# A change to a kernel

A Trainium2 kernel in raw Bass. Each change is traced through the code before it is run; then its result is given, and at the end why.

## The inputs

From the reference program:

~~~python
D_MODEL = 1024
BATCH = 1
SEQ = 128
DEPTH = 1
DEC_BATCH = 1
DEC_SEQ = 2048
PAST_LEN = 128
GRID_W = 64
D_MIX = D_MODEL
D_RNN = D_MIX // 2
D_HY = D_MIX - D_RNN
N_RNN_HEADS = 8
RNN_HEAD_DIM = D_RNN // N_RNN_HEADS
RG_CONV_W = 4
RG_C = 8.0
HY_CONV_W = 3
HY_ORDER = 2
HY_BANDS = 16
HY_EMB = 1 + 2 * HY_BANDS
HY_FH = 64
HY_DECAY_TARGET = 1e-2
HY_DECAY_PCT_SHORT = 0.3
HY_DECAY_PCT_LONG = 1.5
D_FF = ((8 * D_MODEL // 3 + 127) // 128) * 128
FFN_CONV_W = 3
D_IN = 2 * D_RNN + 3 * D_HY
N_MOD = 6
EPS = 1e-6
kernel_name = 'hymba_rglru_hyena_prefix_dit_step'
~~~

The reference program's inputs, by name, type and shape:

~~~text
x_prompt: float32 [1, 128, 1024]
x_sample: float32 [1, 2048, 1024]
state_rglru: float32 [1, 1, 2, 512]
c: float32 [1, 1024]
c_ctx: float32 [1024]
w_ada: float32 [1, 1024, 6144]
b_ada: float32 [1, 6144]
g_norm1: float32 [1, 1024]
g_norm2: float32 [1, 1024]
w_in: float32 [1, 1024, 2560]
rg_conv_w: float32 [1, 4, 512]
rg_conv_b: float32 [1, 512]
rg_gate_w: float32 [1, 2, 2, 8, 64, 64]
rg_gate_b: float32 [1, 2, 2, 512]
rg_a: float32 [1, 2, 512]
hy_conv_w: float32 [1, 3, 1536]
hy_conv_b: float32 [1, 1536]
hf_w1: float32 [1, 33, 64]
hf_b1: float32 [1, 64]
hf_w2: float32 [1, 64, 64]
hf_b2: float32 [1, 64]
hf_w3: float32 [1, 64, 2048]
hf_freq: float32 [1, 2, 64]
hy_bias: float32 [1, 2, 512]
g_rnn_out: float32 [1, 512]
g_hy_out: float32 [1, 512]
w_out: float32 [1, 1024, 1024]
w_up: float32 [1, 1024, 5632]
ffn_conv_w: float32 [1, 3, 3, 2816]
ffn_conv_b: float32 [1, 2816]
w_down: float32 [1, 2816, 1024]
g_final: float32 [1024]
~~~

## The kernel

This version passes the check below. Parts that the changes do not touch are left out, as marked.

~~~python
import math
from contextlib import ExitStack
import numpy as np
import concourse.bass as bass
from concourse import mybir
from concourse.alu_op_type import AluOpType as ALU
F32 = mybir.dt.float32
F32R = mybir.dt.float32r
ACT = mybir.ActivationFunctionType
P = 128
D_MODEL = 1024
KM = D_MODEL // P
SEQ_LAT, SEQ_CTX = 2048, 128
T = SEQ_LAT + SEQ_CTX
# ... lines 15 to 17 left out
CT = D_RNN // P
D_FF = 2816
KF = D_FF // P
HY_BANDS = 16
HY_EMB = 1 + 2 * HY_BANDS
HY_FH = 64
N_MOD = 6
# ... lines 25 to 27 left out
N_IN = 5 * CT
TILE_BLOCKS = [(0, 4), (4, 4), (8, 4), (12, 3), (15, 2)]
TOKEN_BLOCKS = [(first * P, count * P) for first, count in TILE_BLOCKS]
NB = len(TOKEN_BLOCKS)
CTX_AT = SEQ_LAT
TT = T // P
POS_LAT, POS_CTX = 2 * SEQ_LAT, 2 * SEQ_CTX
POS = POS_LAT + POS_CTX
POS_HALF = POS // 2
# ... lines 37 to 48 left out
ADA_EARLY = 2 * D_MODEL
LATE_TILES = N_MOD * KM - ADA_EARLY // P
LATE_PER_TURN = LATE_TILES // (2 * CT)
# ... lines 52 to 59 left out
    def __init__(self, engine, sem, start=0):
        self.engine, self.sem, self.start, self.n = engine, sem, start, 0
# ... lines 62 to 80 left out
def weight_split(nc, pool, wb, n, u, first=False, free=None):
# ... lines 82 to 88 left out
ADA_CHUNKS, MLP_SLOTS = ADA_EARLY // 512, 4
# ... lines 90 to 92 left out
def in_proj(nc, sem, d, keep):
    with ExitStack() as ctx:
        def sb(name, shape, dt=F32):
            return ctx.enter_context(nc.sbuf_tensor(name, shape, dt))
# ... lines 97 to 110 left out
        with ExitStack() as lent:
            def borrowed(name, shape):
                return lent.enter_context(nc.sbuf_tensor(name, shape, F32))
            wada = borrowed("wada", [P, ADA_CHUNKS, KM, 512])
            ada_rows = borrowed("ada_rows_early", [P, 2, 512])[:, 0]
            feats, hidden = borrowed("feats", [P, POS_HALF]), borrowed("hidden", [P, POS_HALF])
# ... lines 117 to 152 left out
        params, ident, mod, act_c = (keep[q] for q in ("params", "ident", "mod", "act_c"))
# ... lines 154 to 170 left out
        flat = [(layer, b - lag * layer) for b in range(npos + lag) for layer in range(2) if 0 <= b - lag * layer < npos]
# ... lines 172 to 186 left out
        with nc.Block() as block:
            @block.sync
            def _(sp):
# ... lines 190 to 195 left out
                def store(n):
# ... lines 197 to 199 left out
                def load_row(t):
                    if t >= 8:
                        before = next(b for b, (first, count) in enumerate(TILE_BLOCKS) if t - 8 < first + count)
# ... lines 203 to 271 left out
            def _(act):
# ... lines 273 to 365 left out
                def evict_first(i):
                    u, b = FIRST_UNITS[i]
                    s, w = TOKEN_BLOCKS[b]
                    bank = banks[:, i % NB]
# ... lines 370 to 430 left out
            def _(dve):
# ... lines 432 to 545 left out
                def mean(b):
# ... lines 547 to 549 left out
                    nc.vector.tensor_scalar(at, at, 1.0 / D_MODEL, EPS, ALU.mult, ALU.add).then_inc(mean_ready, 1)
# ... lines 551 to 623 left out
            def _(pool):
# ... lines 625 to 655 left out
                pool.wait_ge(wb["ready"], N_IN)
# ... lines 657 to 660 left out
            def _(pe):
# ... lines 662 to 670 left out
                def mlp(n):
                    layer, b = flat[n]
                    s, w = POS_BLOCKS[b]
                    if layer == 1:
                        pe.wait_ge(sine_done, flat.index((0, b)) + 1)
# ... lines 676 to 769 left out
def interleave(*lists):
    keyed = [((i + 0.5) / len(x), n, i) for n, x in enumerate(lists) for i in range(len(x))]
    return [lists[n][i] for _, n, i in sorted(keyed)]
def moved(stages, *names):
    out = []
    for stage, j in stages:
        out.append((stage, j))
        if stage in names:
            out.append((stage + "_send", j))
            if j >= 2:
                out.append((stage + "_fetch", j - 2))
            if j == 7:
                out += [(stage + "_fetch", 6), (stage + "_fetch", 7)]
    return out
def one_ahead(producer, consumer):
    return [(producer, 0)] + [x for j in range(8) for x in ((producer, j + 1), (consumer, j)) if x[1] < 8]
def numbered(stage, *which):
    return [(stage, j) for j in which]
CONV_FIRST = (numbered("turn_rows", 0, 1) + numbered("first", 0, 1) + numbered("turn_rows", 2) + numbered("first", 2, 3)
# ... lines 789 to 813 stand in the diff
def hyena(nc, sem, d, keep, finished):
    with ExitStack() as ctx:
        def sb(name, shape, dt=F32):
            return ctx.enter_context(nc.sbuf_tensor(name, shape, dt))
        hidden, decay, w3, f_first_t = (keep[q] for q in ("hidden", "decay", "w3", "f_first_t"))
        first_t, second_t = sb("first_table", [P, 2, P]), sb("second_table", [P, 32, P])
        back1_t, back2_t = sb("back1_table", [P, 32, P]), sb("back2_table", [P, 64])
        ctx_fwd, ctx_inv = sb("ctx_forward_table", [P, 2, 2, P]), sb("ctx_back_table", [P, 2, P])
        v = sb("hy_v", [P, T])
        z = sb("hy_z", [P, T])
        gates = sb("hy_gates", [P, T])
# ... lines 825 to 831 stand in the diff
        f_sent = sb("f_sent", [P, 4, 4, P])
        f_spectrum = sb("f_spectrum", [P, 32, P])
        f_re, f_im = sb("filter_re", [P, 32, P]), sb("filter_im", [P, 32, P])
        ctx_rows, ctx_y, ctx_tmp = sb("ctx_rows", [P, P]), sb("ctx_y", [P, 2, P]), sb("ctx_tmp", [P, 2, P])
        ctx_taps, ctx_f = sb("ctx_taps", [P, 2, P]), sb("ctx_f", [P, 3, P])
        wada, ada_rows = sb("wada_late", [P, 2, KM, P]), sb("ada_rows", [P, P])
        conv_bank = ctx.enter_context(nc.psum_tensor("conv_bank", [P, 4, 512], F32))
        filter_bank = ctx.enter_context(nc.psum_tensor("filter_bank", [P, 3, 512], F32))
        ctx_bank = ctx.enter_context(nc.psum_tensor("ctx_bank", [P, 512], F32)).rearrange("p (r c) -> p r c", r=2)
        ada_sums, ada_turned = ctx_bank[:, 1, 0:P], ctx_bank[:, 1, P:P + 2]
        ada_loaded = [sem("late_ada_loaded0"), sem("late_ada_loaded1")]
        mm = {q: sem(f"{q}_mm") for q in BATCHES}
        out = {q: sem(f"{q}_out") for q in BATCHES}
        sent_done = [sem(f"hy_sent{i}_done") for i in range(4)]
        f_sent_done = [sem(f"f_sent{i}_done") for i in range(4)]
        spectrum_loaded, pairs_loaded, f_spectrum_loaded = (sem(q) for q in (
# ... lines 848 to 850 left out
        v_loaded, gates_loaded, z_stored = sem("hy_v_loaded"), sem("hy_gates_loaded"), sem("hy_z_stored")
# ... lines 852 to 854 left out
        biased, ctx_step, ctx_biased, ctx_copied = (sem(q) for q in ("hy_biased", "ctx_step", "ctx_biased", "ctx_copied"))
        params, ident = keep["params"], keep["ident"]
        hb0 = PARAMS["hy_b"][0]
        def each_turn(engine, batch, both=True):
            for stage, j in FILTER_ONCE:
                batch(stage, j, 0, 0, None, 0)
            for stage, j in SEND_FIRST:
                batch(stage, j, 0, 0, 0, 1)
            for stage, j in FILTER_SECOND + [("ctx_filter", 0)]:
                batch(stage, j, 0, 0, None, 0)
            for turn in range(2 * CT):
                ct, order = divmod(turn, 2)
# ... lines 867 to 884 stand in the diff
                    sp.dma_start(gates[:], d["pre"][ct + (1 + order) * CT]).then_inc(gates_loaded, 16)
                def wait_for_turn(turn):
                    sp.wait_ge(out["back2"], turn * 4 + 8)
                    sp.wait_ge(out["ctx_back"], turn + 2)
# ... lines 889 to 931 stand in the diff
                for dst, src in ((ctx_fwd, "ctx_forward_table"), (ctx_inv, "ctx_back_table"),
# ... lines 933 to 940 stand in the diff
                sp.wait_ge(z_stored, 16 * CT)
            @block.tensor
            def _(pe):
                def batch(stage, j, ct, order, turn, f_turn):
                    if (stage, j) in CONV_CHAIN:
                        at = CONV_CHAIN.index((stage, j))
# ... lines 947 to 953 stand in the diff
                        at = FILTER_CHAIN.index((stage, j))
                        bank = filter_bank[:, at % 3]
                        before, jb = FILTER_CHAIN[at - 3 if at >= 3 else 21 + at]
                        if at >= 3:
                            pe.wait_ge(out[before], f_turn * 8 + (jb + 1))
                            if before == "f_second":
                                pe.wait_ge(re_ready, f_turn * 9 + (jb + 2))
                        elif turn is not None:
                            pe.wait_ge(out[before], f_turn * 8 + (jb - 7))
                            if before == "f_second":
                                pe.wait_ge(re_ready, f_turn * 9 + (jb - 7))
                    four = lambda t: t.rearrange("p (q c) -> p q c", q=4)
                    if stage == "turn_rows":
                        if order == 0:
                            pe.wait_ge(v_loaded, ct * 16 + 16)
                        else:
                            pe.wait_ge(out["back2"], turn * 4 + j // 2 + 3)
                        for q in range(4):
                            last = pe.transpose(four(bank)[:, q], (v, z)[order][:, 4 * j + q:SEQ_LAT:16], ident[:])
                    elif stage == "first":
                        pe.wait_ge(out["turn_rows"], turn * 4 + j // 2 + 1)
                        if j == 0:
                            pe.wait_ge(first_loaded, 16)
                        last = pe.matmul(bank, first_t[:, j % 2], rows[:, j // 2 * 4:j // 2 * 4 + 4]
                                         .rearrange("p s c -> p (s c)"), start=True, stop=True)
                    elif stage == "second":
                        if j == 0:
                            pe.wait_ge(spectrum_loaded, turn * 128 + 128)
                        for q in range(4):
                            g = 4 * j + q
                            last = pe.matmul(four(bank)[:, q], second_t[:, g], spectrum[:, g], start=True, stop=True)
                    elif stage == "back1":
                        pe.wait_ge(slots_ready, turn * 8 + j + 1)
                        if turn == 0 and j == 0:
# ... lines 988 to 999 stand in the diff
                            pe.wait_ge(w3_loaded, f_ct(order, turn, ct) * 16)
                        for q in range(4):
                            rt = 4 * j + q
                            last = pe.matmul(four(bank)[:, q], hidden[:, rt * P:rt * P + P],
                                             w3[:, f_order(order, turn)], start=True, stop=True)
                    elif stage == "f_first":
                        pe.wait_ge(out["taps"], f_turn * 8 + j + 1)
                        last = pe.matmul(bank, f_first_t[:], taps[:, j % 2].rearrange("p q c -> p (q c)"),
                                         start=True, stop=True)
                    elif stage == "f_second":
                        if j == 0:
                            pe.wait_ge(f_spectrum_loaded, f_turn * 128 + 128)
# ... lines 1012 to 1016 left out
                    elif stage == "ctx_turn":
                        if order == 0:
                            pe.wait_ge(v_loaded, ct * 16 + 16)
                        else:
                            pe.wait_ge(out["ctx_back"], turn + 1)
                        pe.wait_ge(out["ctx_filter"], turn + 1)
                        last = pe.transpose(ctx_bank[:, 0, :P], (v, z)[order][:, CTX_AT:T], ident[:])
                    elif stage == "ctx_forward":
                        pe.wait_ge(out["ctx_turn"], turn + 1)
                        pe.wait_ge(out["ctx_taps"], taps_done(turn))
# ... lines 1027 to 1029 left out
                    elif stage == "ctx_back":
                        pe.wait_ge(out["ctx_forward"], turn + 1)
                        pe.wait_ge(out["ctx_taps"], turn + 1)
                        pe.wait_ge(out["ada_turn"], turn * LATE_PER_TURN + LATE_PER_TURN)
# ... lines 1034 to 1036 left out
                    elif stage == "ctx_taps":
                        if turn is not None:
                            pe.wait_ge(out["ctx_turn"], turn + 1)
# ... lines 1040 to 1043 left out
                    elif stage == "ctx_filter":
                        pe.wait_ge(out["ctx_taps"], f_turn + 1)
# ... lines 1046 to 1053 left out
                    elif stage == "ada":
                        pe.wait_ge(ada_loaded[j % 2], turn * 32 + (j // 2 * 16 + 16))
                        if j == 0:
                            pe.wait_ge(out["ctx_forward"], turn + 1)
                        else:
                            pe.wait_ge(out["ada_turn"], turn * LATE_PER_TURN + j)
# ... lines 1060 to 1064 left out
                    elif stage == "ada_turn":
                        pe.wait_ge(out["ada"], turn * LATE_PER_TURN + j + 1)
# ... lines 1067 to 1069 left out
                    last.then_inc(mm[stage], 1)
                each_turn(pe, batch)
            @block.scalar
            def _(act):
                def batch(stage, j, ct, order, turn, f_turn):
                    at = CONV_CHAIN.index((stage, j)) if (stage, j) in CONV_CHAIN else 0
                    bank = conv_bank[:, at % 4, :]
                    filtered = filter_bank[:, FILTER_CHAIN.index((stage, j)) % 3] if (stage, j) in FILTER_CHAIN else None
                    if stage == "turn_rows":
                        act.wait_ge(mm[stage], turn * 4 + j + 1)
                        if j == 2:
                            act.wait_ge(out["back2"], turn * 4 + 4)
                        nc.scalar.activation(rows[:, 4 * j:4 * j + 4].rearrange("p q c -> p (q c)"), bank,
                                             ACT.Copy).then_inc(out[stage], 1)
                    elif stage == "first":
                        act.wait_ge(mm[stage], turn * 8 + j + 1)
                        if sends_before(stage, j, turn, f_turn):
                            act.wait_ge(sent_done[j % 4], sends_before(stage, j, turn, f_turn) * 16)
                        nc.scalar.activation(sent[:, j % 4].rearrange("p q c -> p (q c)"), bank,
                                             ACT.Copy).then_inc(out[stage], 1)
                    elif stage == "f_first":
                        act.wait_ge(mm[stage], f_turn * 8 + j + 1)
                        if sends_before(stage, j, turn, f_turn):
                            act.wait_ge(f_sent_done[j % 4], sends_before(stage, j, turn, f_turn) * 16)
                        nc.scalar.activation(f_sent[:, j % 4].rearrange("p q c -> p (q c)"), filtered,
                                             ACT.Copy).then_inc(out[stage], 1)
                    elif stage == "second":
                        act.wait_ge(mm[stage], turn * 8 + j + 1)
                        if j == 0:
                            act.wait_ge(out["back2"], turn * 4 + 4)
                        if j >= 2:
                            act.wait_ge(slots_ready, turn * 8 + j - 1)
                        to = swapped[:, j % 2].rearrange("p q c -> p (q c)")
                        nc.scalar.activation(to[0:64], bank[64:128], ACT.Copy)
# ... lines 1104 to 1111 stand in the diff
                        to = f_re[:, 4 * j:4 * j + 4].rearrange("p q c -> p (q c)")
                        nc.scalar.activation(to[0:64], filtered[0:64], ACT.Copy)
                        last = nc.scalar.activation(to[64:128], filtered[0:64], ACT.Copy).then_inc(re_ready, 1)
                        if j == 0:
                            act.wait_ge(re_ready, f_turn * 9 + 1)
                            nc.scalar.activation(f_re[96:97, 0], filtered[96:97, 0:P], ACT.Copy).then_inc(re_ready, 1)
                    elif stage == "ctx_turn":
                        act.wait_ge(mm[stage], turn + 1)
                        nc.scalar.activation(ctx_rows[:], ctx_bank[:, 0, :P], ACT.Copy).then_inc(out[stage], 1)
                    elif stage == "ctx_filter":
                        act.wait_ge(mm[stage], f_turn + 1)
# ... lines 1123 to 1125 left out
                        act.wait_ge(ctx_copied, f_turn * 2 + 1)
                        nc.scalar.activation(ctx_f[0:1, 2], ctx_f[0:1, 1], ACT.Copy).then_inc(ctx_copied, 1)
                        act.wait_ge(ctx_copied, f_turn * 2 + 2)
                        nc.scalar.activation(ctx_f[0:1, 1], ctx_f[0:1, 1], ACT.Copy, scale=0.0).then_inc(out[stage], 1)
                    elif stage == "ada":
                        act.wait_ge(mm[stage], turn * LATE_PER_TURN + j + 1)
# ... lines 1132 to 1137 stand in the diff
                pool.sem_inc(out["back2"], 4)
                for name in finished:
                    pool.sem_clear(name)
                def batch(stage, j, ct, order, turn, f_turn):
                    if stage == "second":
                        if j == 0:
                            pool.wait_ge(out["f_second"], turn * 8 + 8)
                        pool.wait_ge(swap_ready, turn * 8 + j + 1)
                        nc.gpsimd.tensor_tensor(swapped[:, j % 2], swapped[:, j % 2], f_im[:, 4 * j:4 * j + 4],
                                                ALU.mult).then_inc(cross_ready, 1)
# ... lines 1148 to 1153 stand in the diff
                        nc.gpsimd.tensor_tensor(view(z[:, :SEQ_LAT]), gated[:, j % 2].rearrange("p (m b) -> p m b", b=8),
                                                view(gates[:, :SEQ_LAT]), ALU.mult).then_inc(out[stage], 1)
                each_turn(pool, batch)
            @block.vector
            def _(dve):
                def batch(stage, j, ct, order, turn, f_turn):
                    at = CONV_CHAIN.index((stage, j)) if (stage, j) in CONV_CHAIN else 0
                    bank = conv_bank[:, at % 4, :]
# ... lines 1162 to 1168 stand in the diff
                        nc.vector.tensor_tensor(flat4(spectrum[:, 4 * j:4 * j + 4]), bank, flat4(f_re[:, 4 * j:4 * j + 4]),
                                                ALU.mult).then_inc(out[stage], 1)
                        dve.wait_ge(out[stage], turn * 8 + j + 1)
                        dve.wait_ge(cross_ready, turn * 8 + j + 1)
                        nc.vector.tensor_tensor(spectrum[:, 4 * j:4 * j + 4], spectrum[:, 4 * j:4 * j + 4],
                                                swapped[:, j % 2], ALU.add).then_inc(slots_ready, 1)
                    elif stage == "back2":
                        dve.wait_ge(mm[stage], turn * 4 + j + 1)
                        if j >= 2:
                            dve.wait_ge(out[stage], turn * 4 + j + 3)
                        nc.vector.scalar_tensor_tensor(
                            out=gated[:, j % 2].rearrange("p (m b) -> p m b", b=8),
                            in0=(v, z)[order][:, :SEQ_LAT].rearrange("p (m b) -> p m b", b=32)[:, :, 8 * j:8 * j + 8], scalar=bias,
                            in1=bank.rearrange("p (b m) -> p m b", b=8), op0=ALU.mult, op1=ALU.add).then_inc(biased, 1)
                    elif stage == "taps":
                        if j == 0 and f_ct(order, turn, ct):
                            dve.wait_ge(decay_loaded, f_ct(order, turn, ct) * 16)
                        dve.wait_ge(mm[stage], f_turn * 8 + j + 1)
                        if j >= 2:
                            dve.wait_ge(mm["f_first"], f_turn * 8 + j - 1)
                        nc.vector.tensor_tensor(flat4(taps[:, j % 2]), filtered, flat4(decay[:, 4 * j:4 * j + 4]),
                                                ALU.mult).then_inc(out[stage], 1)
                    elif stage == "f_second":
                        if j == 0:
                            dve.wait_ge(re_ready, f_turn * 9 + 2)
                        dve.wait_ge(mm[stage], f_turn * 8 + j + 1)
# ... lines 1195 to 1197 left out
                        if j == 0:
                            last.then_inc(im_step, 1)
                            dve.wait_ge(im_step, f_turn * 2 + 1)
                            nc.vector.memset(f_im[32:33, 0], 0.0)
                            nc.vector.memset(f_im[96:97, 0], 0.0).then_inc(im_step, 1)
                            dve.wait_ge(im_step, f_turn * 2 + 2)
# ... lines 1204 to 1206 left out
                    elif stage == "ctx_taps":
                        dve.wait_ge(mm[stage], f_turn + 1)
                        nc.vector.tensor_tensor(flat4(ctx_taps[:]), ctx_bank[:, 1, 0:2 * P], flat4(decay[:, 32:34]),
                                                ALU.mult).then_inc(out[stage], 1)
                    elif stage == "ctx_forward":
                        dve.wait_ge(mm[stage], turn + 1)
# ... lines 1213 to 1222 left out
                    elif stage == "ctx_back":
                        dve.wait_ge(mm[stage], turn + 1)
                        dve.wait_ge(gates_loaded, turn * 16 + 16)
# ... lines 1226 to 1231 stand in the diff
                        dve.wait_ge(mm[stage], turn * LATE_PER_TURN + j + 1)
                        late = bass.ds(turn * LATE_PER_TURN + (ADA_EARLY // P + j), 1)
                        nc.vector.tensor_scalar(keep["mod"][:, late, :], ada_turned.unsqueeze(1),
                                                params[:, bass.ds(turn * LATE_PER_TURN + (PARAMS["ada_b"][0] + ADA_EARLY // P + j), 1)],
                                                None, ALU.add).then_inc(out[stage], 1)
                dve.sem_inc(out["ctx_back"], 1)
                each_turn(dve, batch)
                dve.wait_ge(out["ada_turn"], LATE_TILES)
# ... lines 1240 to 1255 left out
        last = pe.matmul(bank[:, n * P:n * P + P], column(n).broadcast_to([P, P]), ident[:], start=True, stop=True)
    return last
def out_and_up(nc, sem, d, keep, finished):
    pitch = GRID_W + 2
    with ExitStack() as ctx:
        def sb(name, shape, dt=F32):
            return ctx.enter_context(nc.sbuf_tensor(name, shape, dt))
# ... lines 1263 to 1268 left out
        xn = sb("normed", [P, 4, KM, P])
        columns_o, columns_x = sb("out_columns", [P, 2, 2]), sb("up_columns", [P, 1])
        banks = ctx.enter_context(nc.psum_tensor("out_up_banks", [P, 8, 512], F32))
# ... lines 1272 to 1287 left out
        flat = h[:, :2 * row].rearrange("p (s n) -> p s n", n=row)
# ... lines 1289 to 1309 left out
        params, mod, ident, ones = (keep[q] for q in ("params", "mod", "ident", "ones"))
        shift, scale = mod[:, SHIFT2:SHIFT2 + KM, :], keep["scale2"]
        go0, fw0, fb0 = PARAMS["go"][0], PARAMS["ffn_w"][0], PARAMS["ffn_b"][0]
        taps = [(dy, dx) for dy in range(3) for dx in range(3)]
# ... lines 1314 to 1322 left out
        def normed(t):
# ... lines 1324 to 1331 left out
        with nc.Block() as block:
            @block.sync
            def _(sp):
# ... lines 1335 to 1349 left out
                def store_x(t):
                    sp.wait_ge(added, t + 1)
                    sp.dma_start(d["x1"][t], x[:, t % 3]).then_inc(x_stored[t % 3], 16)
                def store_xn(t):
# ... lines 1354 to 1359 left out
                    sp.dma_start(d["normed"][t], xn[:, xn_slot(t)]).then_inc(xn_stored[t % 2], 16)
                def load_xn(t):
# ... lines 1362 to 1372 left out
                    sp.dma_start(reloaded(t), d["normed"][t]).then_inc(xn_loaded[n % 4], 16)
# ... lines 1374 to 1400 left out
                with sp.Fori(1, KF) as f:
# ... lines 1402 to 1405 left out
                    sp.dma_start(d["hidden_ff"][f - 1], h[:]).then_inc(h_stored, 16)
                sp.wait_ge(h_ready, KF)
                sp.dma_start(d["hidden_ff"][KF - 1], h[:]).then_inc(h_stored, 16)
                sp.wait_ge(h_stored, 16 * (KF + 1))
# ... lines 1410 to 1412 left out
            def _(act):
# ... lines 1414 to 1446 left out
                def scale_x(t):
                    act.wait_ge(x_rstd, t + 1)
                    nc.scalar.activation(flat[:, t % 2], x[:, t % 3], ACT.Copy, scale=columns_x[:]).then_inc(x_scaled, 1)
# ... lines 1450 to 1460 left out
                def high(t, again=False):
# ... lines 1462 to 1469 left out
                    nc.scalar.activation(in_tile(xh_first, xh_rest, t), normed(t), ACT.Copy).then_inc(hi_ready, 1)
                def tile(f):
                    for b in range(NB):
                        act.wait_ge(wb["block_done"], block_count(f, GATE, b))
                        start = UP_BLOCKS[b][0] * P
                        for at, width, m in block_parts(b):
                            bank = factor_bank[:, 1] if isinstance(f, int) and b == 0 else gate_bank[:, b % 2]
# ... lines 1477 to 1554 left out
            def _(pe):
# ... lines 1556 to 1572 left out
                def accumulate(t, which_half, n):
                    a = 4 * t + 2 * which_half + n
                    if a >= 5:
                        before, i = divmod(a - 5, 4)
# ... lines 1577 to 1646 left out
            def _(dve):
# ... lines 1648 to 1675 left out
                def residual(t):
# ... lines 1677 to 1680 left out
                    nc.vector.tensor_tensor(x[:, t % 3], x[:, t % 3], flat[:, t % 2], ALU.add).then_inc(added, 1)
# ... lines 1682 to 1767 left out
def ffn_down(nc, sem, d, keep):
    with ExitStack() as ctx:
        def sb(name, shape, dt=F32):
            return ctx.enter_context(nc.sbuf_tensor(name, shape, dt))
# ... lines 1772 to 1779 left out
        banks = ctx.enter_context(nc.psum_tensor("down_banks", [P, 8, 512], F32))
# ... lines 1781 to 1789 left out
        params, mod, ident = keep["params"], keep["mod"], keep["ident"]
# ... lines 1791 to 1810 left out
        with nc.Block() as block:
            @block.sync
            def _(sp):
                def load_h(n):
# ... lines 1815 to 1817 left out
                    for to, at, w in tokens(g):
                        sp.dma_start(h[:, n % 3, to:to + w], d["hidden_ff"][k][:, at:at + w]).then_inc(h_loaded[n % 3], 16)
# ... lines 1820 to 1823 left out
                def load_x(i):
                    if i >= 4:
                        sp.wait_ge(stored[i % 4], 16 * (i // 4))
                    sp.dma_start(x[:, i % 4], d["x1"][DOWN_ORDER[i]]).then_inc(x_loaded[i % 4], 16)
                def store(i):
# ... lines 1829 to 1833 left out
                sp.wait_ge(w_ready, KF)
# ... lines 1835 to 1850 left out
            def _(pe):
                pair = banks.rearrange("p (s n) c -> p s (n c)", n=2)
                spread_columns(pe, pair[:, 3], lambda i: mod[:, GATE2 + i, CTX:CTX + 1], ident, KM).then_inc(spread, 1)
                spread_columns(pe, pair[:, 2], lambda i: params[:, gf0 + i:gf0 + i + 1], ident, KM).then_inc(spread, 1)
                for n, (g, k) in enumerate(steps):
# ... lines 1856 to 1879 left out
                    if g == 0 and k == 0:
                        pe.wait_ge(copied, 4)
                        spread_columns(pe, pair[:, 3], lambda i: mod[:, GATE2 + i, LAT:LAT + 1], ident, KM).then_inc(spread, 1)
# ... lines 1883 to 1918 left out
            def _(dve):
# ... lines 1920 to 1946 left out
                def rstd(i):
                    dve.wait_ge(squared, i + 1)
                    nc.vector.tensor_scalar(column[:], column[:], 1.0 / D_MODEL, EPS, ALU.mult, ALU.add).then_inc(mean_ready, 1)
# ... lines 1950 to 1977 left out
def latent_tables():
    b = np.arange(64)
    first, filter_first = np.zeros((32, 4, 2, 32, 2, 2)), np.zeros((64, 2, 32, 2, 2))
# ... lines 1981 to 1987 left out
    second = np.zeros((32, 2, 64, 2, 64))
    back1 = np.zeros((32, 2, 64, 2, 64))
    for k in range(1, 32):
        w = unit_root(b * k, 4096)[:, None] * unit_root(np.outer(b, b), 64)
        second[k, 0, :, 0], second[k, 1, :, 0], second[k, 0, :, 1], second[k, 1, :, 1] = w.real, -w.imag, w.imag, w.real
        w = w.T
        back1[k, 0, :, 0], back1[k, 1, :, 0], back1[k, 1, :, 1], back1[k, 0, :, 1] = w.real, w.imag, w.real, -w.imag
    w = unit_root(32 * b, 4096)[:, None] * unit_root(np.outer(b, np.arange(32)), 64)
    second[0, 1, :, 0, :32], second[0, 1, :, 1, :32] = w.real, w.imag
    back1[0, 0, :32, 1], back1[0, 1, :32, 1] = 2 * w.real.T, 2 * w.imag.T
    second[0, 0, :, 0, 32], second[0, 0, :, 1, 32] = 1, (-1.0) ** b
    back1[0, 0, 32, 0], back1[0, 1, 32, 0] = 1, (-1.0) ** b
    w = unit_root(np.outer(b, np.arange(1, 32)), 64)
    second[0, 0, :, 0, 33:], second[0, 0, :, 1, 33:] = w.real, w.imag
# ... lines 2002 to 2009 stand in the diff
        re = 2 * np.cos(2 * np.pi * a * k / 64) if k else np.ones(32)
# ... lines 2011 to 2017 stand in the diff
    n, k = np.arange(256), np.arange(128)
    w = unit_root(np.outer(n, k), 256)
    re, im = w.real.copy(), w.imag.copy()
    im[:, 0] = (-1.0) ** n
    forward = np.stack([re, im], 1).reshape(2, P, 2, P)
    back_re, back_im = 2 * w.real.T[:, :P] / 256, 2 * w.imag.T[:, :P] / 256
# ... lines 2024 to 2046 left out
def build(nc, d):
    with ExitStack() as ctx:
# ... lines 2049 to 2054 left out
        keep = {name: ctx.enter_context(nc.sbuf_tensor(name, shape, F32)) for name, shape in (
# ... lines 2056 to 2059 left out
        keep["filled"] = ctx.enter_context(nc.semaphore("filled"))
        home_life = ExitStack()
        for name, shape in (("home", [P, 2 * POS]), ("w3", [P, 2, P]), ("f_first_t", [P, P])):
            keep[name] = home_life.enter_context(nc.sbuf_tensor(name, shape, F32))
# ... lines 2064 to 2082 left out
def units(w, order=None):
# ... lines 2084 to 2086 left out
def layout(x_prompt, x_sample, state_rglru, c, c_ctx, w_ada, b_ada, g_norm1, g_norm2, w_in, rg_conv_w, rg_conv_b,
# ... lines 2088 to 2103 left out
    first, filter_first, second, back1, back2 = latent_tables()
    ctx_forward, ctx_back = context_tables()
    feats, decay = filter_tables()
    up = units(w_up[0])
    arrays = {
# ... lines 2109 to 2111 left out
        "w_ada": w_ada[0][:, :ADA_EARLY].reshape(KM, P, -1, 512).transpose(2, 1, 0, 3),
        "w_ada_late": w_ada[0][:, ADA_EARLY:].reshape(KM, P, LATE_TILES, P).transpose(2, 1, 0, 3),
        "w_in": units(w_in[0], order_in),
        "gate_w": rg_gate_w[0].reshape(4, CT, 2, 64, 64).transpose(1, 2, 3, 0, 4),
        "mlp_w1": hf_w1[0], "mlp_w2": hf_w2[0],
        "mlp_w3": hf_w3[0].reshape(64, 2, 2, CT, P).transpose(3, 2, 0, 1, 4).reshape(CT, P, 2, P),
        "w_out": w_out[0].reshape(KM, P, D_MODEL),
        "w_up": np.stack([up[KF:], up[:KF]], 1).reshape(-1, P, KM, P),
        "w_down": w_down[0].reshape(KF, P, D_MODEL),
        "ident": np.eye(P, dtype=f32), "feats": feats, "decay": decay,
        "first_table": first.astype(f32), "filter_first_table": filter_first.astype(f32), "second_table": second.astype(f32), "back1_table": back1.astype(f32),
        "back2_table": back2.astype(f32), "ctx_forward_table": ctx_forward.astype(f32),
# ... lines 2124 to 2130 stand in the diff
    from concourse.bass_utils import run_bass_kernel_spmd
    nc = bacc.Bacc("TRN2", target_bir_lowering=False, num_devices=1, dynamic_dma_scratch_size=4096)
    arrays = layout(**{name: np.asarray(a) for name, a in inputs.items()})
    d = {name: nc.dram_tensor(name + "_in", list(a.shape), F32, kind="ExternalInput").ap() for name, a in arrays.items()}
    d.update({name: nc.dram_tensor(name + "_dram", shape, F32, kind="Internal").ap() for name, shape in SCRATCH.items()})
# ... lines 2136 to 2139 left out
    y = r.results[0]["y_out"].reshape(T, D_MODEL)
    states = r.results[0]["states_out"].transpose(2, 1, 0).reshape(1, 1, 2, D_RNN)
    return (np.ascontiguousarray(y[SEQ_LAT:])[None], np.ascontiguousarray(y[:SEQ_LAT])[None],
            np.ascontiguousarray(states))
~~~

## The check

Each version is built for the chip and then run in the instruction-level simulator with its race detector on. The run must end, and the outputs must be finite and agree with the reference within bounds. A version can fail by a data race, a semaphore race, a deadlock, NaN or inf, wrong values, a read of memory that it has not written, or a refusal by the build. The simulator fills memory that was never written with NaN and refuses most reads of bytes that still belong to an earlier tile.

## Change 1, to the kernel above

~~~diff
--- before.py
+++ after.py
@@ -789,25 +789,27 @@
               + numbered("turn_rows", 3) + numbered("first", 4, 5, 6, 7))
 CONV_MIDDLE = (numbered("second", 0, 1, 2, 3) + [x for j in range(4) for x in (("back1", j), ("second", j + 4))]
                + numbered("back1", 4, 5, 6, 7))
-CONV_LAST = numbered("back2", 0, 1, 2, 3)
+CONV_LAST = (numbered("turn_pairs", 0, 1, 2, 3) + numbered("back2", 0) + numbered("turn_pairs", 4, 5) + numbered("back2", 1)
+             + numbered("turn_pairs", 6, 7) + numbered("back2", 2, 3))
 FILTER_FIRST, FILTER_SECOND = one_ahead("taps", "f_first"), numbered("f_second", *range(8))
 CONV_CHAIN = CONV_FIRST + CONV_MIDDLE + CONV_LAST
 FILTER_CHAIN = FILTER_FIRST + FILTER_SECOND
-BATCHES = {"turn_rows": 4, "first": 8, "second": 8, "back1": 8, "back2": 4, "taps": 8, "f_first": 8, "f_second": 8,
+BATCHES = {"turn_rows": 4, "first": 8, "second": 8, "back1": 8, "turn_pairs": 8, "back2": 4, "taps": 8, "f_first": 8, "f_second": 8,
            "ctx_turn": 1, "ctx_forward": 1, "ctx_back": 1, "ctx_taps": 1, "ctx_filter": 1,
            "ada": LATE_PER_TURN, "ada_turn": LATE_PER_TURN}
 def ada(j):
-    return [("ada", j), ("ada_turn", j), ("ada_load", j)]
-SEND_FIRST = moved(CONV_FIRST, "first")
-SEND_BACK_ONLY = interleave(moved(CONV_MIDDLE, "back1"), [("bulk", 0)])
-SEND_FILTER = interleave(moved(FILTER_FIRST, "f_first"), [("ctx_turn", 0), ("ctx_taps", 0), ("ctx_forward", 0)] + ada(0))
-SEND_BACK = interleave(moved(CONV_MIDDLE, "back1"), [("bulk", 0)] + ada(1))
-FILTER_ONCE = interleave(moved(FILTER_FIRST, "f_first"), [("ctx_taps", 0)])
-BOTH = ([("store", 0)] + SEND_FILTER + SEND_BACK
-        + interleave(FILTER_SECOND[:6], ada(2) + ada(3) + [("ctx_back", 0)]) + CONV_LAST
-        + interleave(FILTER_SECOND[6:], [("ctx_filter", 0)]))
-ONLY_CONV = ([("ctx_turn", 0), ("ctx_forward", 0)] + ada(0) + ada(1) + SEND_BACK_ONLY
-             + ada(2) + ada(3) + [("ctx_back", 0)] + CONV_LAST)
+    return [("ada", j), ("ada_turn", j)]
+MOVED = ("first", "f_first")
+IN_GAP = 13
+CTX_FORWARD = [("ctx_turn", 0), ("ctx_taps", 0), ("ctx_forward", 0)]
+SEND_FIRST = moved([("bulk_first", 0)] + CONV_FIRST, *MOVED)
+FILTER_ONCE = moved(interleave(FILTER_FIRST, [("ctx_taps", 0)]), *MOVED)
+WITH_FILTER = (CONV_MIDDLE[:2] + FILTER_FIRST[IN_GAP:IN_GAP + 1] + CONV_MIDDLE[2:3] + FILTER_FIRST[IN_GAP + 1:IN_GAP + 2]
+               + CONV_MIDDLE[3:4] + FILTER_FIRST[IN_GAP + 2:] + interleave(CONV_MIDDLE[4:], ada(1) + ada(2)))
+BOTH = moved(interleave(FILTER_FIRST[:IN_GAP], CTX_FORWARD + ada(0)) + WITH_FILTER + [("bulk_last", 0)] + interleave(CONV_LAST, FILTER_SECOND[:6], ada(3) + [("ctx_back", 0)])
+             + interleave(FILTER_SECOND[6:], [("ctx_filter", 0)]), *MOVED)
+ONLY_CONV = moved([("ctx_turn", 0), ("ctx_forward", 0)] + ada(0) + ada(1) + CONV_MIDDLE + ada(2)
+                  + interleave(CONV_LAST, ada(3) + [("ctx_back", 0)]), *MOVED)
 SLOT_ROWS = [j % 2 * 4 + j // 2 for j in range(8)]
 def across(rows):
     return rows.rearrange("(k s) i c -> (s i) k c", s=4)
@@ -825,7 +827,7 @@
         rows = sb("hy_rows", [P, 16, P])
         sent = sb("hy_sent", [P, 4, 4, P])
         spectrum = sb("hy_spectrum", [P, 32, P])
-        pairs = sb("hy_pairs", [P, 32, P])
+        spectrum_c = sb("hy_by_channel", [P, 64, 64])
         swapped = rows[:, 8:].rearrange("p (j q) c -> p j q c", q=4)
         gated = swapped.rearrange("p j q c -> p j (q c)")
         taps = rows[:, :8].rearrange("p (j q) c -> p j q c", q=4)
@@ -867,18 +869,13 @@
                 for stage, j in (SEND_FIRST if turn else []) + (BOTH if turn < 2 * CT - 1 else ONLY_CONV):
                     batch(stage, j, ct, order, turn, turn + 1)
         def sends_before(stage, j, turn, f_turn):
-            return f_turn * 2 + j // 4 if stage == "f_first" else turn * 4 + (2 if stage == "back1" else 0) + j // 4
+            return (f_turn if stage == "f_first" else turn) * 2 + j // 4
         with nc.Block() as block:
             @block.sync
             def _(sp):
                 def load_filter_inputs(ct):
                     sp.dma_start(decay[:], d["decay"][ct]).then_inc(decay_loaded, 16)
                     sp.dma_start(w3[:], d["mlp_w3"][ct]).then_inc(w3_loaded, 16)
-                def load_ada(c):
-                    if c >= 2:
-                        sp.wait_ge(mm["ada"], c - 1)
-                    if c < LATE_TILES:
-                        sp.dma_start(wada[:, c % 2], d["w_ada_late"][c]).then_inc(ada_loaded[c % 2], 16)
                 def load_v(ct):
                     sp.dma_start(v[:], d["pre"][ct]).then_inc(v_loaded, 16)
                 def load_gates(ct, order):
@@ -889,43 +886,31 @@
                 def store_z(ct):
                     sp.dma_start(d["mixed"][ct + CT], z[:]).then_inc(z_stored, 16)
                 def batch(stage, j, ct, order, turn, f_turn):
-                    if stage in ("first_send", "back1_send"):
-                        stage = stage[:-5]
-                        sp.wait_ge(out[stage], turn * 8 + j + 1)
-                        sp.dma_start(d["swap_" + stage][j], sent[:, j % 4]).then_inc(sent_done[j % 4], 16)
+                    if stage == "first_send":
+                        sp.wait_ge(out["first"], turn * 8 + j + 1)
+                        sp.dma_start(d["swap_first"][j], sent[:, j % 4]).then_inc(sent_done[j % 4], 16)
                     elif stage == "f_first_send":
                         sp.wait_ge(out["f_first"], f_turn * 8 + j + 1)
                         sp.dma_start(d["swap_f_first"][j], f_sent[:, j % 4]).then_inc(f_sent_done[j % 4], 16)
                     elif stage == "first_fetch":
                         sp.wait_ge(sent_done[j % 4], sends_before("first", j, turn, f_turn) * 16 + 16)
                         sp.dma_start(spectrum[SLOT_ROWS[j]:P:8], across(d["swap_first"][j])).then_inc(spectrum_loaded, 16)
-                    elif stage == "back1_fetch":
-                        sp.wait_ge(sent_done[j % 4], sends_before("back1", j, turn, f_turn) * 16 + 16)
-                        sp.dma_start(pairs[SLOT_ROWS[j]:P:8], across(d["swap_back1"][j])).then_inc(pairs_loaded, 16)
                     elif stage == "f_first_fetch":
                         sp.wait_ge(f_sent_done[j % 4], sends_before("f_first", j, turn, f_turn) * 16 + 16)
                         sp.dma_start(f_spectrum[SLOT_ROWS[j]:P:8],
                                      across(d["swap_f_first"][j])).then_inc(f_spectrum_loaded, 16)
-                    elif stage == "store":
-                        if order == 0 and ct:
-                            wait_for_turn(turn - 1)
+                    elif stage == "bulk_first" and turn:
+                        wait_for_turn(turn - 1)
+                        if order == 0:
                             store_z(ct - 1)
-                    elif stage == "bulk":
+                        load_gates(ct, order)
+                    elif stage == "bulk_last" and ct + 1 < CT:
                         if order == 1:
-                            wait_for_turn(turn - 1)
-                            load_gates(ct, 1)
-                            if ct + 1 < CT:
-                                load_v(ct + 1)
+                            load_v(ct + 1)
                         else:
-                            if ct:
-                                sp.wait_ge(z_stored, ct * 16)
-                                load_gates(ct, 0)
-                            if ct + 1 < CT:
-                                sp.wait_ge(out["taps"], ct * 16 + 16)
-                                sp.wait_ge(out["ctx_taps"], ct * 2 + 2)
-                                load_filter_inputs(ct + 1)
-                    elif stage == "ada_load":
-                        load_ada(LATE_PER_TURN * turn + 2 + j)
+                            sp.wait_ge(out["taps"], ct * 16 + 16)
+                            sp.wait_ge(out["ctx_taps"], ct * 2 + 2)
+                            load_filter_inputs(ct + 1)
                 sp.dma_start(first_t[:], d["first_table"]).then_inc(first_loaded, 16)
                 load_v(0)
                 sp.dma_start(second_t[:], d["second_table"]).then_inc(second_loaded, 16)
@@ -933,8 +918,8 @@
                                  (back1_t, "back1_table"), (back2_t, "back2_table")):
                     sp.dma_start(dst[:], d[src]).then_inc(tables_loaded, 16)
                 load_gates(0, 0)
-                load_ada(0)
-                load_ada(1)
+                for c in range(2):
+                    sp.dma_start(wada[:, c], d["w_ada_late"][c]).then_inc(ada_loaded[c], 16)
                 each_turn(sp, batch)
                 wait_for_turn(2 * CT - 1)
                 store_z(CT - 1)
@@ -947,7 +932,7 @@
                         bank = conv_bank[:, at % 4, :]
                         if at >= 4:
                             before, jb = CONV_CHAIN[at - 4]
-                            pe.wait_ge(out[before], turn * BATCHES[before] + jb + 1)
+                            pe.wait_ge(biased if before == "back2" else out[before], turn * BATCHES[before] + jb + 1)
                         elif turn:
                             pe.wait_ge(biased, turn * 4 - 3 + at)
                     elif (stage, j) in FILTER_CHAIN:
@@ -988,12 +973,18 @@
                             pe.wait_ge(tables_loaded, 16 * 4)
                         for q in range(4):
                             g = 4 * j + q
-                            last = pe.matmul(four(bank)[:, q], back1_t[:, g], spectrum[:, g], start=True, stop=True)
+                            last = pe.matmul(four(bank)[:, q], spectrum[:, g], back1_t[:, g], start=True, stop=True)
+                    elif stage == "turn_pairs":
+                        if j == 0:
+                            pe.wait_ge(out["back1"], turn * 8 + 8)
+                        flat = spectrum_c[:].rearrange("p r b -> p (r b)")
+                        for q in range(4):
+                            g = 4 * j + q
+                            last = pe.transpose(four(bank)[:, q], flat[:, g:4096:32], ident[:])
                     elif stage == "back2":
-                        if j == 0:
-                            pe.wait_ge(pairs_loaded, turn * 128 + 128)
+                        pe.wait_ge(out["turn_pairs"], turn * 8 + 2 * j + 2)
                         for q in range(8):
-                            last = pe.matmul(bank[:, 64 * q:64 * q + 64], pairs[:, 8 * j + q], back2_t[:],
+                            last = pe.matmul(bank[:, 64 * q:64 * q + 64], spectrum[:, 8 * j + q], back2_t[:],
                                              start=True, stop=True)
                     elif stage == "taps":
                         if j == 0 and f_ct(order, turn, ct):
@@ -1104,8 +1095,7 @@
                         nc.scalar.activation(to[64:128], bank[0:64], ACT.Copy).then_inc(swap_ready, 1)
                     elif stage == "back1":
                         act.wait_ge(mm[stage], turn * 8 + j + 1)
-                        act.wait_ge(sent_done[j % 4], sends_before(stage, j, turn, f_turn) * 16)
-                        nc.scalar.activation(sent[:, j % 4].rearrange("p q c -> p (q c)"), bank,
+                        nc.scalar.activation(spectrum_c[:, 8 * j:8 * j + 8, :].rearrange("p r b -> p (r b)"), bank,
                                              ACT.Copy).then_inc(out[stage], 1)
                     elif stage == "f_second":
                         act.wait_ge(mm[stage], f_turn * 8 + j + 1)
@@ -1132,6 +1122,9 @@
                         if j:
                             act.wait_ge(mm["ada_turn"], turn * LATE_PER_TURN + j)
                         nc.scalar.activation(ada_rows[:], ada_sums, ACT.Copy).then_inc(out[stage], 1)
+                        c = LATE_PER_TURN * turn + j + 2
+                        if c < LATE_TILES:
+                            nc.scalar.dma_start(wada[:, c % 2], d["w_ada_late"][c]).then_inc(ada_loaded[c % 2], 16)
                 each_turn(act, batch)
             @block.gpsimd
             def _(pool):
@@ -1148,6 +1141,8 @@
                     elif stage == "back2":
                         if j == 0:
                             pool.wait_ge(gates_loaded, turn * 16 + 16)
+                            if ct:
+                                pool.wait_ge(z_stored, ct * 16)
                         pool.wait_ge(biased, turn * 4 + j + 1)
                         at = slice(8 * j, 8 * j + 8)
                         view = lambda t: t.rearrange("p (m b) -> p m b", b=32)[:, :, at]
@@ -1162,7 +1157,10 @@
                     filtered = filter_bank[:, FILTER_CHAIN.index((stage, j)) % 3] if (stage, j) in FILTER_CHAIN else None
                     bias = params[:, bass.ds(ct + (hb0 + order * CT), 1)]
                     flat4 = lambda t: t.rearrange("p q c -> p (q c)")
-                    if stage == "second":
+                    if stage == "turn_pairs":
+                        dve.wait_ge(mm[stage], turn * 8 + j + 1)
+                        nc.vector.tensor_copy(flat4(spectrum[:, 4 * j:4 * j + 4]), bank).then_inc(out[stage], 1)
+                    elif stage == "second":
                         if j == 0:
                             dve.wait_ge(re_ready, turn * 9 + 9)
                         dve.wait_ge(swap_ready, turn * 8 + j + 1)
@@ -1226,6 +1224,8 @@
                         nc.vector.scalar_tensor_tensor(out=ctx_tmp[:, 0], in0=(v, z)[order][:, CTX_AT:], scalar=bias,
                                                        in1=ctx_bank[:, 1, :P], op0=ALU.mult, op1=ALU.add).then_inc(ctx_biased, 1)
                         dve.wait_ge(ctx_biased, turn + 1)
+                        if ct:
+                            dve.wait_ge(z_stored, ct * 16)
                         nc.vector.tensor_tensor(z[:, CTX_AT:], ctx_tmp[:, 0], gates[:, CTX_AT:],
                                                 ALU.mult).then_inc(out[stage], 1)
                     elif stage == "ada_turn":
@@ -2002,8 +2002,6 @@
     back1[0, 0, 33:, 0], back1[0, 1, 33:, 0] = 2 * w.real.T, 2 * w.imag.T
     j, s, i = row_places(np.arange(P))
     second = second[:, s // 2, slot_b(j, s % 2, i)]
-    at = np.arange(P)
-    back1 = back1[:, :, :, at // 2 % 2, 32 * (at % 2) + at // 4]
     back2 = np.zeros((32, 2, 2, 32, 2))
     a = np.arange(32)
     for k in range(32):
@@ -2011,7 +2009,6 @@
         im = -2 * np.sin(2 * np.pi * a * k / 64) if k else (-1.0) ** a
         for half in range(2):
             back2[k, 0, half, :, half], back2[k, 1, half, :, half] = re / 4096, im / 4096
-    back2 = back2.reshape(32, 4, 64)[4 * j + i, s]
     return (first.reshape(P, 2, P), filter_first.reshape(P, P), second.reshape(32, P, P).transpose(1, 0, 2),
             back1.reshape(32, P, P).transpose(1, 0, 2), back2.reshape(P, 64))
 def context_tables():
@@ -2124,7 +2121,7 @@
         "ctx_back_table": ctx_back.astype(f32),
     }
     return {name: np.ascontiguousarray(a) for name, a in arrays.items()}
-SCRATCH = {"swap_first": [8, P, 4, P], "swap_back1": [8, P, 4, P], "swap_f_first": [8, P, 4, P], "pre": [N_IN - CT, P, T], "mixed": [KM, P, T], "x1": [TT, P, D_MODEL], "normed": [TT, P, KM, P], "hidden_ff": [KF, P, T], "hidden": [HY_FH, POS]}
+SCRATCH = {"swap_first": [8, P, 4, P], "swap_f_first": [8, P, 4, P], "pre": [N_IN - CT, P, T], "mixed": [KM, P, T], "x1": [TT, P, D_MODEL], "normed": [TT, P, KM, P], "hidden_ff": [KF, P, T], "hidden": [HY_FH, POS]}
 OUTPUTS = {"y": [TT, P, D_MODEL], "states": [P, CT, 2]}
 def kernel(**inputs):
     import concourse.bacc as bacc
~~~

### Trace

1. Hunks in order, without judgement.
- Schedule lists: CONV_LAST gains eight `turn_pairs`; BATCHES gains a `turn_pairs` pair of semaphores; `ada_load`, `store`, `bulk`, `back1_send` and `back1_fetch` go; `bulk_first` and `bulk_last` come.
- SBUF: `pairs` becomes `spectrum_c` [P,64,64].
- `sends_before`: `sent_done` counts two sends per slot per turn.
- SP: the back1 exchange and ada loads go; gates, z, v and filter loads move.
- PE: the bank wait uses `biased` when `before` is back2; back1 swaps operands; `turn_pairs` is new; back2 reads `spectrum`.
- ACT: back1 evicts to `spectrum_c`; `ada` issues the `wada` DMA.
- Pool and DVE: waits on `z_stored`; DVE copies `turn_pairs` into `spectrum`.
- Tables: the back1 column and back2 row permutations go. SCRATCH loses `swap_back1`.

2. Space and operands. `pairs` and `spectrum_c` are both 16384 bytes per partition. `flat[:, g:4096:32]` has 128 elements for each g in 0..31, so each transpose is 128×128 into a quarter bank. `spectrum_c[:, 8*j:8*j+8, :]` has 512 elements, one bank. The copy out of PSUM is on VectorE, which may read PSUM. The two added semaphores count against the 256 on the core, of which some are reserved; the total cannot be formed from the printed lines.

3. Does the algebra still hold? The new back1 computes `spectrum[:, g].T @ back1_t[:, g]`, so channels lie on partitions and the table's output index is free. That index is (part, b), because the removed line indexed exactly those two axes. Hence flat = 128k + 64·part + b.
- For group g the slice picks g + 32i. Thus b = g + 32·(i%2), and i//2 = 2k + part. Partition i after the transpose is (k, part, half).
- `back2` has axes (k, part, half, a, half), and `.reshape(P, 64)` gives rows (k, part, half) and columns 2a+half. They match.
- Time is 64a + 32·half + g = 32m + g, as `"(p (m b) -> p m b", b=32` and `(b m)` in the DVE's back2 require. Example: g=9 is back2 j=1, q=1, columns 64..127, b=9. The `second` table keeps its input row permutation for `first_fetch`; its output is unpermuted like back1's input. Values close.

4. Banks. CONV_CHAIN has 12 + 16 + 12 = 40 entries. tp0–3 are at 28–31, back2 0 at 32, tp4,5 at 33,34, back2 1 at 35, tp6,7 at 36,37, back2 2,3 at 38,39. Last users are bank 0 tp6, bank 1 tp7, bank 2 back2 2, bank 3 back2 3.
- tp6 waits `biased` ≥ 4·turn+1, eviction of back2 0. back2 3 waits `biased` ≥ 4·turn+2, eviction of back2 1. back2 2 at 38 waits tp5's copy.
- Question: the next turn's bank wait at at=0 is only `biased >= turn*4 - 3`, which is back2 0 and not tp6's copy. Can turn_rows 0 overwrite bank 0 under the DVE? On PE back2 3 stands earlier and waits `out["turn_pairs"]` ≥ 8·turn+8, so all eight copies had finished. Banks 0 and 1 are covered. at=2 needs 4·turn-1 (back2 2), and at=3 needs 4·turn (back2 3). Closed.

5. `spectrum` and `spectrum_c` reuse. tp0 waits `out["back1"]` ≥ 8·turn+8, so every back1 read of `spectrum` has ended before the DVE overwrites it. back2 j waits 2j+2 copies, the exact groups 8j..8j+7.
- Next turn's `first_fetch` overwrites `spectrum` by DMA. Its chain is send, `out["first"]`, ACT's wait on `mm["first"]`, and PE's firsts after back2. The Trainium skill's PSUM page says matmuls start and complete in program order, so back2's reads have ended.
- ACT's next back1 write to `spectrum_c` waits `mm["back1"]`, later on PE than the previous transposes. Closed. `swap_first` is refilled only after `spectrum_loaded` let PE pass `second`.

6. Send counts. Only `first` now uses `sent`. At turn 3, j=5, `sends_before` is 7; the fetch waits 128 on slot 1, its eighth send. The eviction waits 112, the seventh. Right. `spectrum_loaded` rises 8×16 per turn against 128·turn+128.

7. Gates, z, v. At turn t>0 `bulk_first` waits back2 ≥ 4t+4 and ctx_back ≥ t+1. Both start from `sem_inc` values 4 and 1, so these are all of turn t-1. Gates then load once per turn: turn 5 is the sixth load, 96 = 16·5+16.
- `store_z(ct-1)` is no longer waited before the gates load. Can z be overwritten while the DMA reads it? Pool's back2 j=0 waits `z_stored` ≥ 16ct, and DVE's ctx_back waits the same before writing `z[:, CTX_AT:]`. The store is issued in `bulk_first` of that turn, so no wait is early or unmeetable.
- `load_v(ct+1)` in order 1 follows that turn's `bulk_first`, after the last order-0 read of v. At turn 0 `bulk_first` falls through harmlessly. Filter inputs wait taps 16ct+16 and ctx_taps 2ct+2, all consumers through f_turn 2ct+1.

8. `wada` from ACT. c = 4·turn+j+2 uses the slot of tile c-2, whose PE reads ended by ACT's `mm[stage]` wait of turn·4+j+1. PE's wait at turn 2, j=3 is 64+32 = 96: tile 11 is the sixth load on semaphore 1. Loads run 0,1 on SP and 2..31 on ACT, 32 in all, with one per semaphore in flight. The DMA page allows plain loads from ACT.

9. Queue order and cycles. FILTER_FIRST has 16 entries, and [:13] ends at f_first 5. WITH_FILTER gives second 0,1, taps 7, second 2, f_first 6, second 3, f_first 7, then the rest.
- FILTER_CHAIN order is kept. f_first 6 needs seven taps, f_first 7 eight.
- DVE's second 1 waits only ACT swaps and Pool, and neither waits on taps 7. ACT's second 2 waits `slots_ready` 8·turn+1, earlier on DVE.
- taps sit in rows 0..7 after all `first` reads; `swapped` sits in rows 8..15. No overlap.
- f_second writes f_re and f_im: PE issues it after back1 7, whose wait of 8·turn+8 on `slots_ready` ends the current reads.
- SP reaches the f_first sends without any late wait, and `bulk_last` stands after them. back2 2 on DVE waits Pool's chunk 0, which needs gates and z_stored already issued. No cycle.

10. The shared ctx bank. Order stays ctx_turn, ctx_taps, ctx_forward, ada 0..3, ctx_back, ctx_filter in BOTH, since `interleave` keeps each list's order. ada 0 waits ctx_forward, each later ada waits the previous ada_turn, and ctx_back waits all four. Some ctx_filter waits are left out, but the relative order they serve is unchanged.

11. Weighing. No fault is found in any printed line. The riskiest access is turn_rows 0's reuse of bank 0 after tp6, closed by PE's `pe.wait_ge(out["turn_pairs"], turn * 8 + 2 * j + 2)` at back2 3. Remaining doubt lies with the unseen semaphore total and ctx lines. The forecast is that the version passes.

Verdict before the run: it passes the check (chance of passing: 88 in 100).

### Result

The version passed the check.

## Why change 1 passed

A near version failed with a data race:

~~~text
PsumBankConflict: PSUM bank conflict (core 0): PE WRITE(conv_bank) and the earlier DVE READ(conv_bank) both use PSUM bank 0, partitions 0-31, and nothing orders them: the earlier instruction is DVE instruction #413 and engine PE is only synchronized with DVE instructions through #412.
[cut]
~~~

From that version to this one:

~~~diff
--- before.py
+++ after.py
@@ -933,5 +933,5 @@
                         if at >= 4:
                             before, jb = CONV_CHAIN[at - 4]
-                            pe.wait_ge(out[before], turn * BATCHES[before] + jb + 1)
+                            pe.wait_ge(biased if before == "back2" else out[before], turn * BATCHES[before] + jb + 1)
                         elif turn:
                             pe.wait_ge(biased, turn * 4 - 3 + at)
~~~

The easiest place to break is bank 0 inside one turn. `back2` 0 stands at index 32 of CONV_CHAIN and `turn_pairs` 6 at index 36, so both use `conv_bank[:, 0, :]`. The DVE must finish its `scalar_tensor_tensor` read of `back2` 0 before PE writes `turn_pairs` 6.

`out["back2"]` at `turn * 4 + 1` cannot order that. It is raised by Pool and starts at 4 through `pool.sem_inc(out["back2"], 4)`. The near version waits for `turn * 4 + 1`, a value already reached before this turn's `back2` 0. `biased` has no start offset and is incremented by the DVE read itself, so `turn * 4 + 1` means exactly that read. `back2` 3 at index 39, following `back2` 1 at index 35 in bank 3, gets the same choice.

The message names a PE write and an earlier DVE read of bank 0, with PE synchronized one DVE instruction short (#412 against #413). The pair is likely `turn_pairs` 6 and the read of `back2` 0, the only bank-0 entry whose `before` is `back2`. Before the change no chain entry had `back2` four places earlier, so the offset was harmless in this wait. The offset rule comes from the code, and the bank conflict from the message; the Trainium skill's PSUM page states the same hazard between two engines.

On a chip. No chip run of this version is shown, and a pass in the simulator leaves that open.

The trace in hindsight. The forecast was right. Step 4 decided it: "tp6 waits `biased` ≥ 4·turn+1, eviction of back2 0" is the line the near version lacks, and its matching count for back2 3, 4·turn+2, also holds. Step 7 noted the start value 4 that makes the other semaphore too early, though step 4 did not join the two. Step 11 ranked the next turn's reuse of bank 0 as riskiest, while the near run failed on tp6 within the turn. Step 2's semaphore total and step 10's context-bank lines rested on left-out code; the pass settles both for the build and the simulator.

To carry over. When a schedule change makes a bank's previous user a stage whose completion semaphore starts at a nonzero value, recompute the generic bank wait with that offset, and check that the semaphore is incremented by the engine that reads the bank, or by one that has waited for that read.
